# A change to a kernel

A Trainium2 kernel in raw Bass. Each change is traced through the code before it is run; then its result is given, and at the end why.

## The inputs

From the reference program:

~~~python
D_MODEL = 2048
BATCH = 1
SEQ = 256
DEPTH = 2
DEC_BATCH = 8
DEC_SEQ = 1
PAST_LEN = 2048
PAGE_SIZE = 128
N_A_LAYERS = DEPTH // 2
N_B_LAYERS = DEPTH - N_A_LAYERS
RMS_EPS = 1e-6
D_POOL = D_MODEL
POOL_WINDOWS = (2, 4, 8, 16)
N_POOL_GROUPS = len(POOL_WINDOWS)
POOL_GROUP_DIM = D_POOL // N_POOL_GROUPS
POOL_STATE = max(POOL_WINDOWS) - 1
HEAD_DIM = 128
DIL_PATTERNS = ((128, 1), (512, 4), (2048, 16))
N_DIL_GROUPS = len(DIL_PATTERNS)
HEADS_PER_GROUP = D_MODEL // 256
N_KV_HEADS = HEADS_PER_GROUP // 2
KV_DIM = N_KV_HEADS * HEAD_DIM
DIL_BLOCK = 128
MAX_WINDOW = max(w for w, _ in DIL_PATTERNS)
N_MEM = 256
MEM_HEADS = 4
MEM_HEAD_DIM = 128
MEM_DIM = MEM_HEADS * MEM_HEAD_DIM
D_FF = -(-8 * D_MODEL // (3 * 256)) * 256
kernel_name = 'yoco_pool_dilated_mem_decoder_step'
~~~

The reference program's inputs, by name, type and shape:

~~~text
x_prompt: float32 [1, 256, 2048]
x_sample: float32 [8, 1, 2048]
mem_prompt: float32 [1, 256, 2048]
state_pool: float32 [1, 8, 15, 2048]
cache_win_k: float32 [8, 2048, 4, 128]
cache_win_v: float32 [8, 2048, 4, 128]
cache_mem_k: float32 [2, 8, 256, 4, 128]
cache_mem_v: float32 [2, 8, 256, 4, 128]
norm_mix: float32 [2, 2048]
norm_mem_q: float32 [2, 2048]
norm_mem_kv: float32 [2, 2048]
norm_ffn: float32 [2, 2048]
pool_w_in: float32 [1, 2048, 2048]
pool_w_group: float32 [1, 4, 512, 512]
pool_scale: float32 [1, 2048]
pool_w_out: float32 [1, 2048, 2048]
norm_kv: float32 [2048]
w_k_shared: float32 [2048, 512]
w_v_shared: float32 [2048, 512]
dil_w_q: float32 [1, 2048, 3072]
dil_w_o: float32 [1, 1024, 2048]
mem_w_q: float32 [2, 2048, 512]
mem_w_k: float32 [2, 2048, 512]
mem_w_v: float32 [2, 2048, 512]
mem_w_o: float32 [2, 512, 2048]
ffn_w_gate: float32 [2, 2048, 5632]
ffn_w_up: float32 [2, 2048, 5632]
ffn_w_down: float32 [2, 5632, 2048]
norm_final: float32 [2048]
~~~

## The kernel

This version passes the check below. Parts that the changes do not touch are left out, as marked.

~~~python
from contextlib import ExitStack
import numpy as np
import concourse.bass as bass
from concourse import mybir
F32 = mybir.dt.float32
F32R = mybir.dt.float32r
ALU = mybir.AluOpType
ACT = mybir.ActivationFunctionType
AX = mybir.AxisListType
P = 128
D = 2048
DC = D // P
# ... lines 13 to 34 left out
PHASES = [
    ("memload0", 0, 2), ("memload1", 0, 1), ("xload", 0, 1), ("memload2", 0, 1),
    ("memv0", 4, 1), ("memk0", 4, 2), ("memv1", 4, 1), ("memk1", 4, 2),
# ... lines 38 to 46 left out
N0, G0 = {}, {}
# ... lines 48 to 58 left out
CACHED = [(("mem", 0), 7), (("mem", 1), 8), (("x", 0), 11), (("x", 1), 12), (("x", 2), 13), (("state", 0), 14)]
# ... lines 60 to 71 left out
GEN = {"memkv0": 0, "mix0": 1, "memq0": 2, "ffn0": 3, "kv": 4, "mix1": 5, "memq1": 6, "ffn1": 7}
# ... lines 73 to 78 left out
XHI = {"memkv0": 0, "mix0": 1}
# ... lines 80 to 82 left out
STAT = {"mem": 1, "mix0": 2, "memq0": 3, "ffn0": 4, "kv": 5, "memq1": 6, "ffn1": 7, "final": 8}
def trunk(nc, a, o):
    (y_p, y_s, pool_p, pool_s, wk_p, wv_p, k_s, v_s, mem_k_p, mem_v_p) = o
    ctx = ExitStack()
    with ctx:
        def sb(name, shape, dt=F32):
            return ctx.enter_context(nc.sbuf_tensor(name, shape, dt))
        def sem(name):
            return ctx.enter_context(nc.semaphore(name))
# ... lines 92 to 97 left out
        kx = sb("kx", [P, 2 * BLK])
# ... lines 99 to 123 left out
        memT = kx[:, :].rearrange("p (m t) -> p m t", m=DC)
# ... lines 125 to 161 left out
        S = tmp[:, 0:1152]
# ... lines 163 to 180 left out
        acc = ctx.enter_context(nc.psum_tensor("acc", [P, 4, 512], F32))
# ... lines 182 to 186 left out
        turned = sem("turned")
        acc_free = sem("acc_free")
# ... lines 189 to 195 left out
        xhi_ready, rows_summed, diag_ready = sem("xhi_ready"), sem("rows_summed"), sem("diag_ready")
        silu_ready = sem("silu_ready")
        zeros_ready = sem("zeros_ready")
# ... lines 199 to 264 left out
        def cached(key, j=0):
            s = CACHED_SLOT[key]
            if key[0] == "mem":
# ... lines 268 to 282 left out
        def load_cached(eng, key):
            kind, i = key
            done = cached_in[CACHED_SLOT[key]]
            if kind == "mem":
# ... lines 287 to 308 left out
        def landed(eng, n, half, more=0):
# ... lines 310 to 316 left out
        def output_item(k):
# ... lines 318 to 320 left out
            banks = ab if c == 1 else acc
# ... lines 322 to 326 left out
        def _(eng):
# ... lines 328 to 362 left out
            load_cached(eng, ("mem", 0))
            load_cached(eng, ("mem", 1))
# ... lines 365 to 392 left out
        def _(eng):
# ... lines 394 to 421 left out
            def side_copy(k, out):
                eng.wait_ge(side_turned, k + 1)
                rows, width = out.shape
                nc.scalar.copy(out, ab[0:rows, 0:2, :].rearrange("p b c -> p (b c)")[:, 0:width]).then_inc(side_free, 1)
            def copy_item(g, out, in_):
                eng.wait_ge(acc_free, g)
                nc.scalar.copy(out, in_).then_inc(acc_free, 1)
            def gain_column(gen, m):
                return GAIN["kv"][0] + m if gen == "kv" else GAIN[gen[:-1]][int(gen[-1])] + m
            def squares(gen, j, g):
                q = SQ0[gen]
                eng.wait_ge(acc_free, g + 1)
# ... lines 434 to 436 left out
            def high_tiles(gen, m0, g=None):
                if g is not None:
                    eng.wait_ge(acc_free, g + 1)
# ... lines 440 to 451 left out
            def memory_keys_turned(l, b):
                eng.wait_ge(kt_ready, KT0[f"m{l}"] + b + 1)
                src = ab[:, 0:2, :] if b < 4 else acc[:, 2 * (G0[f"mq{l}"] % 2):2 * (G0[f"mq{l}"] % 2) + 2, :]
                nc.scalar.copy(KTm(b).rearrange("p h j -> p (h j)"), src.rearrange("p b c -> p (b c)")).then_inc(kt_free, 1)
            def memory_queries(l):
# ... lines 457 to 460 left out
                root(STAT[f"memq{l}"])
# ... lines 462 to 464 left out
            def mem_attention(l):
# ... lines 466 to 471 left out
                def samples_exp(q):
                    softmax_exp([(PsM[:, q, :], acc[:, sc + q, 0:TP], 16 + q, 20 + q)])
# ... lines 474 to 479 left out
                    memory_keys_turned(l, b)
                head_exp(2)
                head_exp(3)
                upto(mo + 2)
                samples_exp(0)
                samples_exp(1)
            def ffn(l):
                for part in range(3):
                    n, g, turns = N0[f"f{l}g{part}"], G0[f"f{l}g{part}"], PARTS[part] // 2
                    def turn(i):
                        hi(n + 2, 4 * i)
                        if part == 0 and isinstance(i, int):
                            root(STAT[f"ffn{l}"])
                            nc.scalar.preload_act_table(ACT.Silu)
                        hi(n + 3, 4 * i)
                        eng.wait_ge(acc_free, 2 * i + (g + 1))
                        nc.scalar.activation(siluF, gateF, ACT.Silu).then_inc(silu_ready, 1)
                        hi(n + 4, 4 * i)
                        hi(n + 5, 4 * i)
                    upto(n + 1)
                    if part == 0:
                        turn(0)
                    with eng.Fori(1 if part == 0 else 0, turns) as i:
                        turn(i)
                    if part < 2:
                        nd = N0[f"f{l}d{part}"]
                        with eng.Fori(0, 4) as i:
                            for j in range(4):
                                hi(nd + 2 + j, 4 * i)
                        at[0] = nd + 18
                    else:
                        at[0] = n + 4 * turns + 2
            def rows_sum(key, c):
                cached_landed(eng, key)
                if c:
                    eng.wait_ge(rows_summed, c)
                nc.scalar.activation(ab[:, :, :].rearrange("p b c -> p (b c)"), cached(key), ACT.Square,
                                     accum_out=ssqc[:, c:c + 1]).then_inc(rows_summed, 1)
            def x_rows_sum(c, half):
                cached_landed(eng, ("x", c))
                eng.wait_ge(rows_summed, 2 + 2 * c + half)
                nc.scalar.activation(ab[:, 2:4, :].rearrange("p b c -> p (b c)"),
                                     cached(("x", c))[:, half * 1024:(half + 1) * 1024], ACT.Square,
                                     accum_out=ssqc[:, 2 + 2 * half + c:3 + 2 * half + c]).then_inc(rows_summed, 1)
            def high_x(gen, m, src, width):
                c = GAIN[gen[:-1]][0 if gen == "memkv0" else int(gen[-1])] + m
                return nc.scalar.activation(xs[:, m, 0, 0:width], src, ACT.Copy, scale=gains[:, c:c + 1]).then_inc(xhi_ready, 1)
            eng.dma_start(ident[:, :], a["c_ident"]).then_inc(ident_in, 16)
            for j, name in enumerate(("norm_mem_kv", "norm_mix", "norm_mem_q", "norm_ffn")):
                eng.dma_start(gain_rows[32 * j:32 * (j + 1), 0:P], a[name].rearrange("l (m p) -> (l m) p", p=P)).then_inc(gains_in, 16)
            for j, name in enumerate(("norm_kv", "norm_final")):
# ... lines 531 to 550 stand in the diff
            eng.wait_ge(rows_summed, 2)
            nc.scalar.activation(stdc[:, 0:2], ssqc[:, 0:2], ACT.Sqrt, bias=eps[:, :], scale=1.0 / D).then_inc(std_ready, 1)
            for m in range(DC):
                c = GAIN["memkv"][1] + m
                nc.scalar.activation((hA, hB)[m // 8][:, m % 8, 0, 0:TP], memT[:, m, :], ACT.Copy,
                                     scale=gains[:, c:c + 1]).then_inc(high_ready, 1)
            upto(N0["memk0"] + 1)
            eng.wait_ge(std_ready, STAT["mem"] + 1)
            for c in range(2):
                for half in range(2):
                    x_rows_sum(c, half)
                upto(N0["memk0"] + 2 + c)
            upto(N0["memv1"])
            eng.wait_ge(half_used, 2 * (N0["memk0"] + 4))
            for m in range(DC):
                high_x("mix0", m, x[:, m, :], T)
                if m % 4 == 3 and m < 12:
                    upto(N0["memv1"] + 1 + m // 4)
            upto(N0["win"] + 2)
            root(STAT["mix0"])
            upto(N0["grp"] + 1)
            for gi in range(4):
                upto(N0["grp"] + gi + 2)
                for j in range(2):
                    g = G0["grp"] + 2 * gi + j
                    eng.wait_ge(half_used, 2 * (N0["grp"] + gi) + 1 + j)
                    eng.wait_ge(acc_free, g)
                    for m in range(2):
                        c = GAIN["scale"][0] + 4 * gi + 2 * j + m
                        last = nc.scalar.activation(zF[:, 2 * gi + j, m, :], acc[:, 2 * (g % 2) + m, 0:T], ACT.Copy, scale=gains[:, c:c + 1])
                    last.then_inc(acc_free, 1)
            for j in range(8):
                upto(N0["wout"] + 2 * j + 3)
                high_tiles("memq0", 2 * j, G0["wout"] + j)
            memory_queries(0)
            mem_attention(0)
            high_items("ffn0", 0)
            ffn(0)
            for q in range(4):
                upto(N0["f0d2"] + 3 * q + 4)
                for j in range(2):
                    high_tiles("kv", 4 * q + 2 * j, G0["f0d2"] + 2 * q + j)
            upto(N0["ksh"] + 2)
            root(STAT["kv"])
            upto(N0["vsh"] + 3)
            side_copy(SIDE["kt"], stage)
            upto(N0["dq"])
            side_copy(SIDE["kt"] + 1, stage2[0:TS, 0:MEMD])
            for m in range(0, DC, 2):
                if m % 8 == 0:
                    eng.wait_ge(half_used, 2 * (N0["vsh"] + 3 + m // 8))
# ... lines 602 to 616 left out
            def dil_keys(b):
                if b in (0, 3):
                    eng.wait_ge(s_ready, NH_MEM + (NH - 2 if b == 0 else NH))
                for part in range(2):
                    g = gk + 2 * b + part
                    eng.wait_ge(turned, TURN0["dk"] + 2 * b + part + 1)
                    if part:
                        nc.scalar.copy(KTb(b)[:, :, P].rearrange("p (g k) -> p g k", g=NG),
                                       KT[:, :, TP + b].rearrange("p (o k) -> p o k", o=1).to_broadcast([P, NG, KVH]))
                    copy_item(g, KTb(b)[:, 6 * part:6 * part + 6, 0:P],
                              acc[:, 2 * (g % 2):2 * (g % 2) + 2, :].rearrange("p b (s c) -> p (b s) c", c=P)[:, 0:6, :])
# ... lines 628 to 652 left out
            root(STAT["final"], 0, 3)
            for k in range(1, 6, 2):
                eng.wait_ge(turned, TURN0["y"] + k + 1)
# ... lines 656 to 660 left out
        def _(eng):
# ... lines 662 to 666 left out
            def item_free(g, more=0):
                if g >= 2:
                    eng.wait_ge(acc_free, more + (g - 1))
            def products(out, s, col, tile, first, last):
                hi_, lo_ = tile
                w_hi, w_lo = whi[:, s, col:col + P], wlo[:, s, col:col + P]
                mm(out, w_hi, hi_, start=first, stop=False)
                mm(out, w_hi, lo_, start=False, stop=False)
                return mm(out, w_lo, hi_, start=False, stop=last)
            def xtile(k, width=T):
                return xs[:, k, 0, 0:width], xs[:, k, 1, 0:width]
            def htile(k, width=T):
                h, k = (hA, k) if k < 8 else (hB, k - 8)
                return h[:, k, 0, 0:width], h[:, k, 1, 0:width]
            def xs_wait(gen):
                return lambda k: eng.wait_ge(xs_ready, 16 * GEN[gen] + k + 1)
            def h_wait(base):
                return lambda k: eng.wait_ge(h_ready, base + k // 2 + 1) if k % 2 == 0 else None
            def pair_item(n, g, nb, tile, ready=None, nmore=0, gmore=0, width=T, after_first=None, halves=None):
                item_free(g, gmore)
                for i in range(nb):
                    for k in range(8):
                        if k % 4 == 0:
                            block_ready(n + i, k // 4, nmore)
                        if ready is not None:
                            ready(8 * i + k)
                        for m in range(2):
                            last = products(acc[:, 2 * (g % 2) + m, 0:width], (n + i) % NSPLIT, k * 256 + m * P,
                                            tile(8 * i + k, width), i == k == 0, i == nb - 1 and k == 7)
                        if k % 4 == 3:
                            last.then_inc(half_used, 1)
                            if halves is not None and 2 * i + k // 4 in halves:
                                halves[2 * i + k // 4]()
                    if i == 0 and after_first is not None:
                        after_first()
            def pair_phase(name, items, nb, tile, ready=None, width=T, after_first=None):
                for j in range(items):
                    pair_item(N0[name] + nb * j, G0[name] + j, nb, tile, ready if j == 0 else None, width=width,
                              after_first=after_first if j == 0 else None)
            def pair_loop(name, turns, items, tile, ready=None):
                with eng.Fori(0, turns) as i:
                    for j in range(items):
                        pair_item(N0[name] + 2 * j, G0[name] + j, 2, tile, ready if j == 0 else None,
                                  nmore=2 * items * i, gmore=items * i)
            def quad_item(n, g, nb, tile, ready, after_first=None):
                for i in range(nb):
                    block_ready(n + i, 1)
                    for m in range(4):
                        if i == 0 and m % 2 == 0:
                            item_free(g + m // 2)
                        for k in range(4):
                            if m == 0 and ready is not None:
                                ready(4 * i + k)
                            last = products(acc[:, 2 * ((g + m // 2) % 2) + m % 2, 0:T], (n + i) % NSPLIT,
# ... lines 721 to 727 stand in the diff
                    s = (n + i) % NSPLIT
                    for k in range(4):
                        if k % 2 == 0:
                            eng.wait_ge(hi_ready, 2 * (n + i) + k // 2 + 1)
                        if ready is not None:
                            ready(4 * i + k)
                        w_hi = whi[:, s, k * 512:(k + 1) * 512]
                        for c in range(2):
                            x_hi, x_lo = (part[:, c * P:(c + 1) * P] for part in (tile or xtile)(4 * i + k))
                            mm(acc[:, 2 * (g % 2) + c, :], x_hi, w_hi, start=i == k == 0, stop=False)
                            mm(acc[:, 2 * (g % 2) + c, :], x_lo, w_hi, start=False, stop=False)
                    for k in range(4):
                        if k % 2 == 0:
                            eng.wait_ge(lo_ready, 2 * (n + i) + k // 2 + 1)
                        w_lo = wlo[:, s, k * 512:(k + 1) * 512]
                        for c in range(2):
                            x_hi = (tile or xtile)(4 * i + k)[0][:, c * P:(c + 1) * P]
# ... lines 745 to 751 stand in the diff
                    eng.wait_ge(side_free, k)
                for rows, j, n, src in parts:
                    last = nc.tensor.transpose(ab[0:rows, j // 4, (j % 4) * P:(j % 4) * P + n],
                                               src, ident[0:src.shape[0], 0:src.shape[0]])
                last.then_inc(side_turned, 1)
            def turn_item(g, parts):
                item_free(g)
                for rows, j, n, src in parts:
                    last = nc.tensor.transpose(acc[0:rows, 2 * (g % 2) + j // 4, (j % 4) * P:(j % 4) * P + n],
                                               src, ident[0:src.shape[0], 0:src.shape[0]])
                last.then_inc(turned, 1)
            def row_statistics(k, d, samples):
                eng.wait_ge(diag_ready, d)
                for c in range(2):
                    last = mm(ab[:, 3, c * P:(c + 1) * P], ones[:, :], sq_flat[:, c * P:(c + 1) * P], start=True, stop=True)
                if samples:
                    last = mm(ab[:, 3, TP:T], ones[:, :], ssq[:, 0, 0:TS], start=True, stop=True)
                last.then_inc(stat_ready, 1)
            def statistics(k):
                eng.wait_ge(sq_added, 7 * (k - 2))
                for m in range(2):
                    last = mm(ab[:, 3, 0:T], ones[:, :], ssq[:, m, :], start=m == 0, stop=m == 1)
                last.then_inc(stat_ready, 1)
            def final_statistics(of, first):
                for c in range(3):
                    tn = P if c < 2 else TS
                    for m in range(2):
                        last = mm(ab[0:tn, 3, 300 + c:301 + c], of[:, m, c * P:c * P + tn], ones[:, 0:1],
                                  start=first and c == m == 0, stop=not first and m == 1, skip_group_check=True)
                return last
            def mem_attention(l):
                n, g = N0[f"mq{l}"], G0[f"mq{l}"]
                h0, k0 = H0[f"m{l}"], KT0[f"m{l}"]
                sc, vo = 2 * (g % 2), 2 * ((g + 1) % 2)
                def scores(h):
                    eng.wait_ge(acc_free, g + h // 2 + 1)
                    if h == 0:
                        eng.wait_ge(kt_free, k0 + 4)
                    if h >= 2:
                        eng.wait_ge(e_ready, E0[f"m{l}"] + h - 1)
                    for q in range(2):
                        last = mm(ab[:, h % 2, q * TP:(q + 1) * TP], qm[:, h, q * P:(q + 1) * P], mKT[:, l, h, :],
                                  start=True, stop=True)
                    last.then_inc(s_ready, 1)
                def turn_probabilities(h):
                    following(eng, p_ready)
                    for k in range(2):
                        for q in range(2):
                            last = nc.tensor.transpose(ab[:, 2, k * TP + q * P:k * TP + (q + 1) * P],
                                                       Pm[:, h % 2, q, k * P:(k + 1) * P], ident[:, :])
                    last.then_inc(t_ready, 1)
                def weigh(h):
# ... lines 804 to 806 left out
                    out = acc[:, vo + 1, 0:TP] if h % 2 else ab[:, 3, 0:TP]
# ... lines 808 to 810 left out
                def turn_keys(b):
                    key = (f"mk{l}", b // 2)
                    cached_landed(eng, key)
                    if b == 4:
                        eng.wait_ge(acc_free, g + 1)
# ... lines 816 to 818 left out
                    for h in range(NH_MEM):
                        for k in range(2):
                            j = 2 * h + k
                            dst = (ab[:, j // 4] if b < 4 else acc[:, sc + j // 4])[:, (j % 4) * P:(j % 4 + 1) * P]
                            last = nc.tensor.transpose(dst, rows[:, b % 2, k, h * P:(h + 1) * P], ident[:, :])
                    last.then_inc(kt_ready, 1)
                def sample_scores(q):
                    eng.wait_ge(qz_ready, l + 1)
                    eng.wait_ge(kt_free, k0 + TS)
                    for h in range(NH_MEM):
                        for b in range(4 * q, 4 * q + 4):
                            r = 32 * (b % 4)
                            last = mm(acc[r:r + NH_MEM, sc + q, 0:TP], QzM[:, b, h, :], KTm(b)[:, h, :],
# ... lines 832 to 839 left out
                def sample_values(q, between=None):
# ... lines 841 to 843 left out
                    for k in range(2):
                        for h in range(NH_MEM):
                            for b in range(4 * q, 4 * q + 4):
                                rows = cached((f"mv{l}", b // 2)).rearrange("p (b k c) -> p b k c", b=2, k=2)
                                r = 32 * (b % 4)
                                last = mm(acc[r:r + NH_MEM, vo + q, 0:P], PTzM[:, k, b, h, :],
# ... lines 850 to 857 left out
                pair_item(n, g, 2, xtile, xs_wait(f"memq{l}"), after_first=lambda: statistics(STAT[f"memq{l}"]),
# ... lines 859 to 880 left out
            def dil_scores(h):
                a_, hh, kv = (h // 2) % 2, h % 2, h // 2
                eng.wait_ge(acc_free, G0["dq"] + 3 * (h // 2) + 3)
# ... lines 884 to 911 left out
            def dil_sample_scores(q):
                eng.wait_ge(acc_free, gk + 8 * q + 8)
# ... lines 914 to 945 left out
            def dil_turn_outputs(q):
                following(eng, os_ready)
                nc.tensor.transpose(acc[:, q, 0:P], Os[:, q, :], ident[:, :]).then_inc(t_ready, 1)
            def dil_last():
                dil_scores(6)
                dil_turn_keys(0)
                dil_scores(7)
                dil_turn_keys(1)
                dil_turn_keys(2)
                dil_turn(6)
                dil_turn_keys(3)
                dil_out(6)
                dil_turn_keys(4)
                dil_turn(7)
                dil_sample_scores(0)
                dil_out(7)
                dil_turn_keys(5)
                dil_turn_keys(6)
                dil_turn_samples(0)
                dil_turn_keys(7)
                dil_sample_scores(1)
                dil_sample_values(0)
                dil_turn_samples(1)
                dil_turn_outputs(0)
                dil_sample_values(1)
                dil_turn_outputs(1)
            eng.wait_ge(ones_ready, 1)
            for i in range(12):
                mm(acc[:, 3, 0:P], ones[:, :], ones[:, :], start=True, stop=True)
            eng.wait_ge(ident_in, 16)
            eng.wait_ge(zeros_ready, 1)
            def turn_memory(g, c, j):
                cached_landed(eng, ("mem", c))
                turn_item(g, [(P, m, P, cached(("mem", c))[:, (8 * j + m) * P:(8 * j + m + 1) * P]) for m in range(8)])
            turn_memory(G0["memload0"], 0, 0)
            turn_memory(G0["memload0"] + 1, 0, 1)
            turn_memory(G0["memload1"], 1, 0)
            eng.wait_ge(gains_in, GAINS_IN)
            turn_item(G0["xload"], [(P, 0, P, gain_rows[:, 0:P]), (P, 1, 48, gain_rows[0:48, P:2 * P])])
            turn_memory(G0["memload2"], 1, 1)
            def turn_memory_keys(l):
                eng.wait_ge(acc_free, G0[f"memk{l}"] + 2)
                side_turn(SIDE["mk"] + l, [(P, 4 * c + h, P, mKT[:, l, h, c * P:(c + 1) * P])
                                           for c in range(2) for h in range(NH_MEM)])
            def turn_x(i):
                c, j = divmod(i, 2)
                cached_landed(eng, ("x", c))
                side_turn(SIDE["xt"] + i, [(P, m, P, cached(("x", c))[:, (8 * j + m) * P:(8 * j + m + 1) * P]) for m in range(8)])
            def turn_x_samples():
                cached_landed(eng, ("x", 2))
                side_turn(SIDE["xs"], [(P, m, 2 * TS, cached(("x", 2))[:, m * P:(m + 1) * P]) for m in range(8)])
            def turn_state(j):
# ... lines 998 to 1004 stand in the diff
                      halves={0: lambda: turn_x(3), 1: lambda: turn_state(0), 2: lambda: turn_state(1)})
            value_phase("memv1", htile, lambda k: eng.wait_ge(low_ready, k + 1), lambda: turn_memory_keys(0))
            pair_phase("memk1", 2, 2, htile, width=TP)
            pair_item(N0["win"], G0["win"], 2, xtile, xs_wait("mix0"),
                      after_first=lambda: row_statistics(STAT["mix0"], 2, True), halves={0: lambda: turn_memory_keys(1)})
            for j in range(1, 8):
                pair_item(N0["win"] + 2 * j, G0["win"] + j, 2, xtile)
            for gi in range(4):
                quad_item(N0["grp"] + gi, G0["grp"] + 2 * gi, 1, lambda k, gi=gi: htile(4 * gi + k), h_wait(2 * gi))
            def new_rows(j):
                return [(23, m, P, ut[:, 8 * j + m, :]) for m in range(8)]
            for j in range(8):
                pair_item(N0["wout"] + 2 * j, G0["wout"] + j, 2, htile, h_wait(H0["z"]) if j == 0 else None,
                          halves={0: lambda: side_turn(SIDE["ut"], new_rows(0)), 1: lambda: side_turn(SIDE["ut"] + 1, new_rows(1))}
                          if j == 0 else None)
            def ffn(l):
                for part in range(3):
                    g_, d_ = f"f{l}g{part}", f"f{l}d{part}"
                    turns = PARTS[part] // 2
                    if part == 0:
                        pair_item(N0[g_], G0[g_], 2, xtile, xs_wait(f"ffn{l}"), after_first=lambda: statistics(STAT[f"ffn{l}"]))
                        pair_item(N0[g_] + 2, G0[g_] + 1, 2, xtile)
                        with eng.Fori(1, turns) as i:
                            for j in range(2):
                                pair_item(N0[g_] + 2 * j, G0[g_] + j, 2, xtile, nmore=4 * i, gmore=2 * i)
                    else:
                        pair_loop(g_, turns, 2, xtile)
                    base = H0[f"f{l}"] + sum(PARTS[:part]) // 2
                    if part < 2:
                        pair_loop(d_, 4, 2, htile, h_wait(base))
                    else:
                        for q in range(4):
                            quad_item(N0[d_] + 3 * q, G0[d_] + 2 * q, 3, htile, h_wait(base) if q == 0 else None)
            def mem_layer(l):
                mem_attention(l)
                eng.wait_ge(h_ready, H0[f"m{l}"] + 5)
                for i in range(4):
                    quad_item(N0[f"mo{l}"] + i, G0[f"mo{l}"] + 2 * i, 1, htile, None)
                ffn(l)
            mem_layer(0)
            pair_phase("ksh", 2, 2, xtile, xs_wait("kv"), after_first=lambda: statistics(STAT["kv"]))
            def turn_shared(k, of, g):
                eng.wait_ge(acc_free, g + 2)
                side_turn(SIDE[k], [(P, 4 * c + h, P, of[:, h, c * P:(c + 1) * P]) for c in range(2) for h in range(KVH)])
            def turn_shared_samples(k, of):
                side_turn(SIDE[k] + 1, [(TS, h, P, of[:, h, TP:T]) for h in range(KVH)])
            keys = {0: lambda: turn_shared("kt", KT, G0["ksh"]), 1: lambda: turn_shared_samples("kt", KT)}
            values = {0: lambda: turn_shared("vt", VT, G0["vsh"]), 2: lambda: turn_shared_samples("vt", VT)}
            pair_item(N0["vsh"], G0["vsh"], 2, xtile)
            pair_item(N0["vsh"] + 2, G0["vsh"] + 1, 2, xtile, halves=keys)
            steps = [lambda h: dil_scores(h), lambda h: dil_scores(h + 1), lambda h: dil_turn(h), lambda h: dil_out(h),
                     lambda h: dil_turn(h + 1), lambda h: dil_out(h + 1)]
            for hp in range(4):
                for g in range(NG):
                    n, gi = N0["dq"] + 6 * hp + 2 * g, G0["dq"] + 3 * hp + g
                    first = (lambda hp=hp, g=g: steps[2 * g](2 * hp - 2)) if hp else None
                    pair_item(n, gi, 2, xtile, xs_wait("mix1") if hp == g == 0 else None, after_first=first,
# ... lines 1062 to 1068 left out
            for k in range(6):
# ... lines 1070 to 1079 left out
                elif k == 3:
                    eng.wait_ge(std_ready, STAT["final"] + 1)
# ... lines 1082 to 1085 left out
                for m in range(8):
                    last = nc.tensor.transpose((ab if c == 1 else acc)[0:rows, at + m // 4, (m % 4) * P:(m % 4 + 1) * P],
                                               xg[:, 8 * j + m, t0:t0 + rows], ident[:, :])
                last.then_inc(turned, 1)
        @block.vector
        def _(eng):
# ... lines 1092 to 1105 left out
            def banks(g, width=T):
                return acc[:, 2 * (g % 2):2 * (g % 2) + 2, 0:width]
            def columns(g):
                return acc[:, 2 * (g % 2):2 * (g % 2) + 2, :].rearrange("p b (s c) -> p (b s) c", c=P)
            def twice(ap):
                return ap.rearrange("p (o t) -> p o t", o=1).to_broadcast([P, 2, ap.shape[1]])
            def rms(k, width=T, cols=0, signal=None):
                eng.wait_ge(std_ready, k + 1)
                if width:
                    v.reciprocal(R[:, 0:width], std[:, 0:width])
                if cols:
                    v.reciprocal(Rc[:, 0:2], stdc[:, 0:2])
                if cols == 3:
                    last = v.reciprocal(Rc[0:TS, 2:3], stdc[0:TS, 2:3])
                    if signal is not None:
                        last.then_inc(signal, 1)
                eng.drain()
            def split_x(gain, m0, width=T):
                def dst(m, part):
                    return xs[:, m, part, 0:width]
                for m in (m0, m0 + 1):
                    v.tensor_scalar(dst(m, 0), x[:, m, 0:width], gains[:, gain + m:gain + m + 1], None, ALU.mult)
                eng.drain()
                for m in (m0, m0 + 1):
                    v.scalar_tensor_tensor(out=dst(m, 1), in0=x[:, m, 0:width], scalar=gains[:, gain + m:gain + m + 1],
                                           in1=dst(m, 0).bitcast(F32), op0=ALU.mult, op1=ALU.subtract).then_inc(xs_ready, 1)
            def low_tiles(gen, m0):
                for m in (m0, m0 + 1):
                    c = GAIN["kv"][0] + m if gen == "kv" else GAIN[gen[:-1]][int(gen[-1])] + m
                    eng.wait_ge(xs_high, XS0[gen] + m + 1)
                    v.scalar_tensor_tensor(out=xs[:, m, 1, :], in0=x[:, m, :], scalar=gains[:, c:c + 1],
                                           in1=xs[:, m, 0, :].bitcast(F32), op0=ALU.mult, op1=ALU.subtract).then_inc(xs_ready, 1)
            def add_x(g, m0):
                dst = x[:, m0:m0 + 2, :]
                v.tensor_tensor(dst, banks(g), dst, ALU.add).then_inc(acc_free, 1)
            def final_tiles(m0):
                eng.drain()
                for m in (m0, m0 + 1):
                    c = GAIN["final"][0] + m
                    last = v.tensor_scalar(xg[:, m, :], x[:, m, :], gains[:, c:c + 1], None, ALU.mult)
                last.then_inc(y_ready, 1)
            def split_h(h, t, src, tn=2):
                v.tensor_copy(h[:, t, 0, :], src)
                eng.drain()
                v.tensor_tensor(h[:, t, 1, :], src, h[:, t, 0, :].bitcast(F32), ALU.subtract).then_inc(h_ready, 1)
            side = ab[:, 0:2, :].rearrange("p b c -> p (b c)")
            side_columns = ab[:, 0:2, :].rearrange("p b (s c) -> p (b s) c", c=P)
            v.memset(ones[:, :], 1.0).then_inc(ones_ready, 1)
            v.memset(eps[:, :], EPS)
            v.memset(ab[:, :, :], 0.0).then_inc(zeros_ready, 1)
            def memory_turned(g, c, j):
# ... lines 1157 to 1167 stand in the diff
                eng.wait_ge(xhi_ready, 16 * XHI[gen] + m + 1)
                v.scalar_tensor_tensor(out=xs[:, m, 1, 0:width], in0=src, scalar=gains[:, c:c + 1],
                                       in1=xs[:, m, 0, 0:width].bitcast(F32), op0=ALU.mult, op1=ALU.subtract).then_inc(xs_ready, 1)
            def low_memory(m):
                h, k, c = (hA, hB)[m // 8], m % 8, GAIN["memkv"][1] + m
                eng.wait_ge(high_ready, m + 1)
                v.scalar_tensor_tensor(out=h[:, k, 1, 0:TP], in0=memT[:, m, :], scalar=gains[:, c:c + 1],
                                       in1=h[:, k, 0, 0:TP].bitcast(F32), op0=ALU.mult, op1=ALU.subtract).then_inc(low_ready, 1)
            def diagonals(c0):
                eng.wait_ge(rows_summed, 6 if c0 else 2)
                if c0:
                    v.tensor_tensor(ssqc[:, 2:4], ssqc[:, 2:4], ssqc[:, 4:6], ALU.add)
                    eng.drain()
                for c in range(2):
                    last = v.tensor_scalar(sq_flat[:, c * P:(c + 1) * P], ident[:, :], ssqc[:, c0 + c:c0 + c + 1], None, ALU.mult)
                return last
            def memory_keys(l, j):
                block_used(N0[f"memk{l}"] + 2 * j + 1)
                g = G0[f"memk{l}"] + j
                v.tensor_tensor(mKT[:, l, 2 * j:2 * j + 2, :], banks(g, TP), twice(R[:, 0:TP]), ALU.mult).then_inc(acc_free, 1)
            def memory_values(l):
                g = G0[f"memv{l}"]
                block_used(N0[f"memv{l}"] + 3)
                for c in range(2):
                    last = v.tensor_scalar(mV[:, l, c, :], acc[:, 2 * (g % 2) + c, :], Rc[:, c:c + 1], None, ALU.mult)
                last.then_inc(acc_free, 1)
            def memory_keys_staged(l):
                eng.wait_ge(side_turned, SIDE["mk"] + l + 1)
                v.tensor_copy((stage_u, stage2)[l], side).then_inc(side_free, 1)
            def x_turned(i):
                c, j = divmod(i, 2)
                eng.wait_ge(side_turned, SIDE["xt"] + i + 1)
                v.tensor_copy(x[:, 8 * j:8 * j + 8, c * P:(c + 1) * P], side_columns).then_inc(side_free, 1)
            def x_samples_turned():
                eng.wait_ge(side_turned, SIDE["xs"] + 1)
                v.tensor_copy(x[:, :, TP:T].rearrange("p (h m) b -> p m b h", h=2),
                              side_columns[:, :, 0:2 * TS].rearrange("p m (b h) -> p m b h", h=2)).then_inc(side_free, 1)
            def state_turned(j):
                eng.wait_ge(side_turned, SIDE["st"] + j + 1)
                for q in range(2):
                    w = 2 << (2 * j + q)
                    rows = side_columns[:, 4 * q:4 * q + 4, 0:TS * NST].rearrange("p s (b t) -> p s b t", t=NST)
                    last = v.tensor_reduce(wsum[:, 8 * j + 4 * q:8 * j + 4 * q + 4, :], rows[:, :, :, NST - (w - 1):NST],
                                           AX.X, ALU.add)
                last.then_inc(side_free, 1)
# ... lines 1213 to 1222 stand in the diff
            upto(N0["memk0"])
            memory_values(0)
            x_samples_turned()
            upto(N0["memk0"] + 1)
            x_turned(0)
            x_turned(1)
            upto(N0["memk0"] + 2)
            x_turned(2)
            memory_keys(0, 0)
            x_turned(3)
            upto(N0["memk0"] + 3)
            state_turned(0)
            state_turned(1)
            eng.wait_ge(stat_ready, STAT["mem"])
            diagonals(2)
            squares = sq_flat[:, TP:TP + P].rearrange("p (m b) -> p m b", b=TS)
            v.tensor_tensor(squares, x[:, :, TP:T], x[:, :, TP:T], ALU.mult)
            eng.drain()
            v.tensor_reduce(ssq[:, 0, 0:TS], squares.rearrange("p m b -> p b m"), AX.X, ALU.add).then_inc(diag_ready, 1)
            for m in range(6, 12):
                low_memory(m)
            upto(N0["memv1"])
            memory_keys(0, 1)
            for m in range(12, DC):
                low_memory(m)
            for m in range(DC):
                low_x("mix0", m, x[:, m, :], T)
                if m in (3, 7, 11):
                    upto(N0["memv1"] + 1 + m // 4)
                if m == 3:
                    memory_keys_staged(0)
            upto(N0["memk1"])
            memory_values(1)
            upto(N0["memk1"] + 2)
            memory_keys(1, 0)
            upto(N0["memk1"] + 3)
            v.memset(tmp[:, 0:6 * UP], 0.0)
            upto(N0["win"])
            memory_keys(1, 1)
            upto(N0["win"] + 1)
            memory_keys_staged(1)
            eng.drain()
            for j in range(8):
                n, g = N0["win"] + 2 * j, G0["win"] + j
                upto(n + 2)
                if j == 0:
                    eng.wait_ge(mask_in, 32)
                    rms(STAT["mix0"])
                if j == 4:
                    eng.wait_ge(stored[1], STORED[1])
                upto(n + 3)
# ... lines 1274 to 1278 left out
                v.tensor_tensor(usm, b[:, :, TP:T], twice(R[:, TP:T]), ALU.mult).then_inc(acc_free, 1)
# ... lines 1280 to 1299 left out
            for gi in range(4):
                upto(N0["grp"] + gi + 2)
                for j in range(2):
                    block_used(N0["grp"] + gi)
                    eng.wait_ge(acc_free, G0["grp"] + 2 * gi + j + 1)
# ... lines 1305 to 1342 left out
            def mem_attention(l):
# ... lines 1344 to 1346 left out
                def queries(j):
                    block_used(n + 2 * j + 1)
                    v.tensor_tensor(qm[:, 2 * j:2 * j + 2, :], banks(g + j), twice(R[:, :]), ALU.mult).then_inc(acc_free, 1)
# ... lines 1350 to 1361 left out
                def head_finish(h):
                    following(eng, o_ready)
                    head_out(h, acc[:, 2 * ((g + 1) % 2) + 1, 0:TP] if h % 2 else ab[:, 3, 0:TP])
                def samples_max(q):
                    eng.wait_ge(scored, SC0[f"m{l}"] + 4 * q + 4)
                    maxima([(acc[:, 2 * (g % 2) + q, 0:TP], 16 + q, AX.X)])
# ... lines 1368 to 1377 left out
                def samples_rows(q):
                    eng.wait_ge(v_used, VU0[f"m{l}"] + 4 * q + 4)
                    v.tensor_copy(Os[:, q, :], acc[:, 2 * ((g + 1) % 2) + q, 0:P]).then_inc(os_ready, 1)
# ... lines 1381 to 1383 left out
                rms(STAT[f"memq{l}"])
# ... lines 1385 to 1435 left out
            def ffn(l, gen):
                for part in range(3):
                    n, g, turns = N0[f"f{l}g{part}"], G0[f"f{l}g{part}"], PARTS[part] // 2
                    e0 = 22 * l + sum(PARTS[:part]) // 2
                    def turn(i, h, t):
                        first = part == 0 and isinstance(i, int)
                        lo(n + 2, 4 * i)
                        if first:
                            rms(STAT[f"ffn{l}"])
                        lo(n + 3, 4 * i)
                        block_used(n + 1, 4 * i)
                        v.tensor_tensor(gateF, banks(g), twice(R[:, :]), ALU.mult).then_inc(acc_free, 1)
# ... lines 1448 to 1453 left out
                        v.tensor_tensor(upF, banks(g + 1), siluF, ALU.mult).then_inc(acc_free, 1)
# ... lines 1455 to 1466 left out
                    if part < 2:
                        nd, gd = N0[f"f{l}d{part}"], G0[f"f{l}d{part}"]
                        with eng.Fori(0, 4) as i:
                            for j in range(2):
# ... lines 1471 to 1474 left out
                                v.tensor_tensor(dst, banks(gd + j), dst, ALU.add).then_inc(acc_free, 1)
# ... lines 1476 to 1494 left out
            for j in range(2):
                upto(n + 2 * j + 2)
                if j == 0:
                    rms(STAT["kv"])
                upto(n + 2 * j + 3)
                block_used(n + 2 * j + 1)
                v.tensor_tensor(KT[:, 2 * j:2 * j + 2, :], banks(G0["ksh"] + j), twice(R[:, :]), ALU.mult).then_inc(acc_free, 1)
            v.memset(Vrep, 0.0)
            for j in range(2):
# ... lines 1504 to 1511 left out
                v.tensor_tensor(VT[:, 2 * j:2 * j + 2, :], banks(G0["vsh"] + j), twice(R[:, :]), ALU.mult).then_inc(acc_free, 1)
# ... lines 1513 to 1552 left out
            for hp in range(4):
                for j in range(6):
                    n, g = N0["dq"] + 6 * hp + j, G0["dq"] + 3 * hp + j // 2
                    upto(n + 2)
                    if j % 2:
                        block_used(n)
                        dst = qd[:, hp % 2, j // 2]
                        v.tensor_tensor(dst, banks(g), twice(R[:, :]), ALU.mult).then_inc(acc_free, 1)
# ... lines 1561 to 1604 left out
            samples_out(acc[:, 0, 0:P], NH, 0)
            dil_samples_rows(1)
            following(eng, t_ready)
            samples_out(acc[:, 1, 0:P], NH, 1).then_inc(h_ready, 1)
# ... lines 1609 to 1619 left out
            rms(STAT["final"], 0, 3, rms_ready)
            for k in range(0, 6, 2):
                eng.wait_ge(turned, TURN0["y"] + k + 1)
# ... lines 1623 to 1625 left out
        def _(eng):
# ... lines 1627 to 1633 left out
            def taken(g):
                eng.wait_ge(acc_free, g + 1)
# ... lines 1636 to 1735 left out
~~~

## The check

Each version is built for the chip and then run in the instruction-level simulator with its race detector on. The run must end, and the outputs must be finite and agree with the reference within bounds. A version can fail by a data race, a semaphore race, a deadlock, NaN or inf, wrong values, a read of memory that it has not written, or a refusal by the build. The simulator fills memory that was never written with NaN and refuses most reads of bytes that still belong to an earlier tile. The race detector takes semaphore waits and drains, with what follows from them, as order. Queue order serves between TensorE's matmuls and transposes, except in the row-tile case below; on another engine it does not order a compute instruction's write after an earlier compute instruction's read, whatever the distance. It also counts as data races, when nothing orders them, two engines on one PSUM bank and 32-partition quadrant, reads included; two matmuls from different row tiles of one tiling mode into one bank and quadrant; and two Pool instructions in which different Q7 cores both read or both write the same 16 partitions, the cores being counted from each operand's start partition. A wait on an engine's compute instruction covers its earlier compute instructions. Most reads of SBUF or PSUM bytes last written under another tensor's name are refused, padding included.

## Change 1, to the kernel above

~~~diff
--- before.py
+++ after.py
@@ -531,20 +531,25 @@
                 eng.dma_start(gain_rows[16 * j:16 * (j + 1), P:2 * P], a[name].rearrange("(m p) -> m p", p=P)).then_inc(gains_in, 16)
             eng.dma_start(gain_rows[32:48, P:2 * P], a["pool_scale"].rearrange("l (m p) -> (l m) p", p=P)).then_inc(gains_in, 16)
             nc.scalar.preload_act_table(ACT.Copy)
-            eng.wait_ge(zeros_ready, 1)
-            for c in range(2):
-                rows_sum(("mem", c), c)
+            def memory_turned(g, c, j):
+                eng.wait_ge(turned, g + 1)
+                eng.wait_ge(acc_free, g)
+                src = acc[:, 2 * (g % 2):2 * (g % 2) + 2, :].rearrange("p b (s c) -> p (b s) c", c=P)
+                nc.scalar.copy(memT[:, 8 * j:8 * j + 8, c * P:(c + 1) * P], src).then_inc(acc_free, 1)
+            memory_turned(G0["memload0"] + 1, 0, 1)
             at[0] = 1
             hi_half(0, 0)
             eng.wait_ge(acc_free, G0["xload"] + 1)
             for m in range(DC):
-                if m == 8:
-                    eng.wait_ge(acc_free, G0["memload2"] + 1)
                 high_x("memkv0", m, memT[:, m, :], TP)
                 if m == 1:
                     hi_half(0, 1)
+                    memory_turned(G0["memload2"], 1, 1)
                 if m % 4 == 3 and m < 12:
                     upto(1 + m // 4)
+            eng.wait_ge(zeros_ready, 1)
+            for c in range(2):
+                rows_sum(("mem", c), c)
             eng.dma_start(mask[:, :, :], a["c_mask"]).then_inc(mask_in, 16)
             eng.dma_start(invc, a["c_inv"]).then_inc(mask_in, 16)
             root(STAT["mem"], TP)
@@ -721,7 +726,7 @@
                                             k * 512 + m * P, tile(4 * i + k), i == k == 0, i == nb - 1 and k == 3)
                         if m % 2 == 1:
                             last.then_inc(half_used, 1)
-            def value_phase(name, tile, ready, after):
+            def value_phase(name, tile, ready, after, behind=0):
                 n, g = N0[name], G0[name]
                 item_free(g)
                 for i in range(4):
@@ -745,7 +750,7 @@
                             last = mm(acc[:, 2 * (g % 2) + c, :], x_hi, w_lo, start=False, stop=i == 3 and k == 3)
                         if k % 2 == 1:
                             last.then_inc(half_used, 1)
-                    if i == 0:
+                    if i == behind:
                         after()
             def side_turn(k, parts):
                 if k:
@@ -998,7 +1003,8 @@
                 cached_landed(eng, ("state", 0))
                 side_turn(SIDE["st"] + j, [(P, m, TS * NST, cached(("state", 0), j)[0:TS * NST, m * P:(m + 1) * P])
                                            for m in range(8)])
-            value_phase("memv0", None, xs_wait("memkv0"), lambda: row_statistics(STAT["mem"], 1, False))
+            value_phase("memv0", None, xs_wait("memkv0"), lambda: row_statistics(STAT["mem"], 1, False),
+                        behind=3)
             pair_item(N0["memk0"], G0["memk0"], 2, xtile, width=TP,
                       halves={0: lambda: turn_x_samples(), 1: lambda: turn_x(0), 2: lambda: turn_x(1), 3: lambda: turn_x(2)})
             pair_item(N0["memk0"] + 2, G0["memk0"] + 1, 2, xtile, width=TP,
@@ -1157,11 +1163,11 @@
                 eng.wait_ge(turned, g + 1)
                 v.tensor_copy(memT[:, 8 * j:8 * j + 8, c * P:(c + 1) * P], columns(g)).then_inc(acc_free, 1)
             memory_turned(G0["memload0"], 0, 0)
-            memory_turned(G0["memload0"] + 1, 0, 1)
+            eng.wait_ge(acc_free, G0["memload1"])
             memory_turned(G0["memload1"], 1, 0)
             eng.wait_ge(turned, TURN0["xload"] + 1)
             v.tensor_copy(gains[:, :], acc[:, 2 * (G0["xload"] % 2), 0:176]).then_inc(acc_free, 1)
-            memory_turned(G0["memload2"], 1, 1)
+            eng.wait_ge(acc_free, G0["memload2"] + 1)
             eng.drain()
             def low_x(gen, m, src, width):
                 c = GAIN[gen[:-1]][0 if gen == "memkv0" else int(gen[-1])] + m
@@ -1213,10 +1219,9 @@
             eng.wait_ge(ident_in, 16)
             for m in range(DC):
                 low_x("memkv0", m, memT[:, m, :], TP)
-                if m == 1:
-                    diagonals(0).then_inc(diag_ready, 1)
                 if m % 4 == 3:
                     upto(m // 4)
+            diagonals(0).then_inc(diag_ready, 1)
             rms(STAT["mem"], TP, 2)
             for m in range(6):
                 low_memory(m)
~~~

### Trace

1. Hunks in order.
- ScalarE: the early `rows_sum` pair (writes all of `ab`, `ssqc[:, 0:2]`; increments `rows_summed`) moves behind the `high_x("memkv0", ...)` loop. A ScalarE `memory_turned` copies items 1 and 4 from `acc` to `memT` and increments `acc_free`. The wait `acc_free >= G0["memload2"] + 1` at `m == 8` goes.
- TensorE: `value_phase` gains `behind`. The `after()` call moves from block `i == 0` to `i == behind`.
- TensorE: `memv0` passes `behind=3`, so `row_statistics` (bank 3 of `ab`) comes after block 3.
- VectorE: items 1 and 4 are no longer copied. Waits on `acc_free` replace them.
- VectorE: `diagonals(0)` (reads `ssqc`, writes `sq_flat`, increments `diag_ready`) moves behind the `low_x` loop.

2. Item numbers. `PHASES` gives items 2, 1, 1, 1 for `memload0`, `memload1`, `xload`, `memload2`. So `G0` is 0, 2, 3, 4, and `memv0` is item 5. Even items use `acc` banks 0 and 1, odd items banks 2 and 3.

3. Can the `acc_free` increments swap between the two engines?
- VectorE copies item 0: value 1.
- ScalarE waits `turned >= 2` and `acc_free >= 1`, copies item 1: value 2.
- VectorE waits `acc_free >= 2`, copies item 2: value 3. Item 3 (`gains`) follows: value 4.
- ScalarE has `eng.wait_ge(acc_free, G0["xload"] + 1)`, which is 4, then `acc_free >= 4` again inside `memory_turned`, and copies item 4: value 5.
- VectorE waits for 5 before it goes on.
Each increment waits for the one before it or follows it on the same engine, so there is no semaphore race. The wait `eng.wait_ge(acc_free, G0["memload1"])` closes the only place where item 2 could have overtaken item 1.

4. Banks and operand legality. TensorE writes item 2 after `item_free(2)` (`acc_free >= 1`), item 3 after 2, item 4 after 3, and item 5 after 4. Item 5 takes banks 2 and 3, last read for item 3. The wait for 4 alone still lets ScalarE read banks 0 and 1 for item 4, which are other banks. ScalarE may read PSUM and write SBUF. The source view is 8 by 128 per partition, as is the destination `memT[:, 8:16, c*128:(c+1)*128]`. There is no bank conflict.

5. Is there a deadlock from the later statistics?
- ScalarE needs `turned >= 5` at `m == 1`. TensorE reaches item 4 with `acc_free >= 3`, already given by VectorE.
- `low_x` needs `xhi_ready`, and ScalarE supplies 2 before its copy of item 4. It goes on once the copy is issued.
- The value phase no longer needs `diag_ready` before block 3 has been issued. With one conversion block in flight per four tiles, hi and lo conversions of block 3 may wait for block 0, which needs only tiles 0 to 3.
- After the loop ScalarE issues `rows_sum`, VectorE waits `rows_summed >= 2`, increments `diag_ready`, TensorE issues `row_statistics`, ScalarE takes `root`, and VectorE takes `rms`.
The printed waits form no cycle.

6. Who writes `memT` before `high_x` reads it? Tile `m` reads `memT[:, m, 0:256]`, both column halves.
- `m` 0 to 7: items 0 and 2, by VectorE. `acc_free >= 4` covers both.
- `m` 8 to 15, columns 0:128: item 1, a ScalarE copy. The same `acc_free >= 4` is past its increment to 2, so it is covered.
- `m` 8 to 15, columns 128:256: item 4, a ScalarE copy issued at `m == 1`, after the last `acc_free` wait that this loop contains.
The old line `eng.wait_ge(acc_free, G0["memload2"] + 1)` at `m == 8` is removed and no later one replaces it.

7. Does ScalarE's own queue order item 4's write before the read at `m == 8`? The check accepts waits and drains as order, and, outside the row-tile case, queue order between TensorE's matmuls and transposes. ScalarE is not in that exception. The Trainium skill (VectorE: DVE Perf Modes, the DRAIN section) says a same-engine read-after-write is not made safe by the pipeline flush, and measures a stale ScalarE accumulator output read as the next operation's `scale`. The code agrees in its habits: `split_h` puts `eng.drain()` between its two instructions, and `rows_sum` waits on its own `rows_summed` before overwriting `ab`.

8. Could something else order it, indirectly? Between the copy at `m == 1` and the read at `m == 8` ScalarE issues `high_x` 2 to 7 (no wait in it), `upto(1)` and `upto(2)`. In `ffn`, `upto(n + 1)` is followed by `hi(n + 2, ...)`, so `upto` is inclusive: blocks 1 and 2 are converted here. A conversion waits for its landed DMA and, when a slot is reused, that DMA waits for `half_used`.
- A `half_used` wait would close the gap: `half_used` of block 0 needs `xs_ready`, which VectorE gives after `acc_free >= 5`.
- That wait exists for block 2 only if `NSPLIT` is 2. The constant is left out. With 2, `upto(N0["grp"] + gi + 2)` on ScalarE would already wait for block `grp + gi`, and the following `eng.wait_ge(half_used, 2 * (N0["grp"] + gi) + 1 + j)` would be idle. So would `block_used(n + 1)` behind `lo(n + 3, 4 * i)` in `ffn`, and `block_used(n)` behind `upto(n + 2)` in the `dq` loop. These explicit waits fit three slots or more, where block 2 has a fresh slot.
- The landing waits belong to the first weight blocks. Whether those DMAs wait for VectorE's conversion is in left-out lines; no printed line ties blocks 1 and 2 to it.
With three slots the first conversion that reuses a slot would be block 3, at `m == 11`, after tiles 8 to 11 have been read. The suspicion stands.

9. VectorE's reads of the same bytes: `low_x` waits through `eng.wait_ge(acc_free, G0["memload2"] + 1)`, which covers ScalarE's copy and its earlier item 1. The added line closes that side.

10. `ab` accesses. `rows_sum` waits `zeros_ready`, then writes all banks. TensorE's first `ab` write in this stretch is `row_statistics`, behind `diag_ready`, which follows `rows_summed >= 2`. `side_turn` follows in TensorE's order, and ScalarE's writes are finished. The `memv0` items use `acc`, so no bank is shared. Whether a weight load takes the cached `("mem", c)` slots first is in left-out lines, so it cannot be judged.

11. Weighing. Counts, banks and progress close. What remains is ScalarE writing `memT[:, 8:16, 128:256]` at `m == 1` and reading it from `m == 8` with no wait on that copy. It is missing on every schedule if the split ring has three slots or more. The forecast is a data race on `memT`, with doubt only from the unseen slot count and landing waits.

Verdict before the run: it fails with a data race (chance of passing: 17 in 100).

### Result

The version failed with a data race.

~~~text
RaceCondition: Single-core race (core 0)
READ(kx) without proper synchronization with prior op WRITE(kx) which is Activation instruction #14, but this READ is only synchronized with Activation instructions through #9.
Prior Instruction I-1304 : ACT TensorCopy wait:S[acc_free]>=4 out=[dt.float32@kx_set+2176:[[4096, 128], [256, 8], [1, 128]]] in=[dt.float32@acc_set:[[2048, 128], [1, 1024]]]  update:S[acc_free]++1
Current Instruction I-1319 : ACT Activation out=[dt.float32r@xs_set+4224:[[8448, 128], [1, 256]]] in=[dt.float32@kx_set+2048:[[4096, 128], [1, 256]], 0, dt.float32@gains_set+8:[[176, 128], [1, 1]], 0] func=ActivationFunctionType.Copy  update:S[xhi_ready]++1
~~~

## Trying a fix

Step 6 found this, with steps 7 and 8. Activation #14 (I-1304) is the item 4 copy, its output starting at kx+2176; I-1319 reads from kx+2048, tile 8, synchronized only through #9. The repair restores the `acc_free >= G0["memload2"] + 1` wait at `m == 8`.

~~~diff
--- before.py
+++ after.py
@@ -542,4 +542,6 @@
             eng.wait_ge(acc_free, G0["xload"] + 1)
             for m in range(DC):
+                if m == 8:
+                    eng.wait_ge(acc_free, G0["memload2"] + 1)
                 high_x("memkv0", m, memT[:, m, :], TP)
                 if m == 1:
~~~

The value 5 of `acc_free` is reached only by the item 4 copy, so tiles 8 to 15 are read after it has landed. The next increment follows `rms(STAT["mem"], TP, 2)` on VectorE, hence this wait, so no semaphore race or deadlock arises. The remaining risk is the later `rows_sum`: a weight load in left-out lines may take the cached memory slots first, and only the run shows that. Chance of passing: 77 in 100.

The patched version passed the check.

The run confirms that the wait for 5 orders the item 4 copy before tile 8 is read and brings no deadlock or semaphore race in the check; the patched version was not run on a chip. It cures the fault and keeps the ScalarE copies and the later statistics. Tiles 2 to 7 still stand between copy and wait. An `eng.drain()` on ScalarE before tile 8 would be another order that the check accepts; it was not run.

## Why change 1 failed

The deciding rule is the check's: on ScalarE queue order does not serve for a write followed by a read; a wait or drain must. In the starting kernel VectorE made this copy, and the wait at `m == 8` ordered it.

Harm on a chip is unclear. The Trainium skill (VectorE: DVE Perf Modes) measures stale same-engine reads between neighbouring instructions and says one intervening VectorE instruction removes them. Here `high_x` 2 to 7 stand between on ScalarE, for which that measurement gives no such distance.

The trace in hindsight. The forecast was right. Step 6 found the copy, the read and the missing wait; step 7 supplied the rule. Step 4 is false in one detail: "banks 2 and 3, last read for item 3". The `gains` copy reads `acc[:, 2 * (G0["xload"] % 2), 0:176]`, bank 2 only; bank 3 was last read for item 1, and `acc_free >= 4` covers both.

Step 8 inferred three slots or more from idle waits and left the landing waits open. The message settles what matters there: no wait up to `m == 8` covers the copy. It does not print the slot count. Step 10's question about the cached slots rested on left-out lines; the patched version's pass settles it for the check.

To carry over. When a copy moves from another engine onto the ScalarE queue that later reads its result, check that a drain, or a wait that follows from the increment of the copy or of a later ScalarE compute instruction, directly or through other engines, stands between the copy and the first overlapping read; an earlier wait for a lower value does not cover it.
